# Re-timing of the output-gate reduction, the Strassen left-operand preparation and the mLSTM output stages in the step schedule

A Trainium2 kernel in Tile, reviewed for correctness before it was run.

## The reference

~~~python
import math
import jax, jax.numpy as jnp
from jax import lax
import numpy as np
D_MODEL = 1024
BATCH = 1
SEQ = 256
DEPTH = 1
ATT_HEADS = 8
ATT_HEAD_DIM = D_MODEL // ATT_HEADS
ATT_WIDTH = ATT_HEADS * ATT_HEAD_DIM
MOBA_BLOCK = 256
MOBA_TOPK = 3
Q_CHUNK = 16
REL_BUCKETS = 32
REL_MAX_DIST = 128
ML_HEADS = 4
ML_HEAD_DIM = D_MODEL // ML_HEADS
ML_WIDTH = ML_HEADS * ML_HEAD_DIM
ML_CHUNK = 64
CONV_WIDTH = 4
EPS = 1e-6
NEG_INF = -1e30
SPLIT = [ATT_WIDTH] * 4 + [ML_WIDTH] * 5 + [ML_HEADS, ML_HEADS] + [D_MODEL, D_MODEL]
D_IN = sum(SPLIT)
SPLIT_IDX = tuple(int(i) for i in np.cumsum(SPLIT)[:-1])
kernel_name = 'moba_mlstm_gated_hybrid'
def _rmsnorm(x, w):
    xf = x.astype(jnp.float32)
    y = xf * lax.rsqrt(jnp.mean(xf * xf, axis=-1, keepdims=True) + EPS)
    return (y * w.astype(jnp.float32)).astype(x.dtype)
def _rel_bucket(dist):
    max_exact = REL_BUCKETS // 2
    n = jnp.maximum(dist, 0)
    nf = jnp.maximum(n, 1).astype(jnp.float32)
    large = max_exact + (jnp.log(nf / max_exact) / math.log(REL_MAX_DIST / max_exact)
                         * (REL_BUCKETS - max_exact)).astype(jnp.int32)
    large = jnp.minimum(large, REL_BUCKETS - 1)
    return jnp.where(n < max_exact, n, large)
def _moba_attention(q, k, v, rel_bias):
    B, H, S, d = q.shape
    nb = -(-S // MOBA_BLOCK)
    s_pad = nb * MOBA_BLOCK
    topk = min(MOBA_TOPK, nb)
    pad = ((0, 0), (0, 0), (0, s_pad - S), (0, 0))
    kp = jnp.pad(k, pad)
    vp = jnp.pad(v, pad)
    k_blocks = kp.reshape(B, H, nb, MOBA_BLOCK, d)
    v_blocks = vp.reshape(B, H, nb, MOBA_BLOCK, d)
    k_mean = jnp.mean(k_blocks.astype(jnp.float32), axis=3)
    bias_hb = rel_bias.T.astype(jnp.float32)
    scale = d ** -0.5
    bi = jnp.arange(B)[:, None, None, None]
    hi = jnp.arange(H)[None, :, None, None]
    hi5 = jnp.arange(H)[None, :, None, None, None]
    blk_ids = jnp.arange(nb)
    offs = jnp.arange(MOBA_BLOCK)
    def chunk(start):
        qc = lax.dynamic_slice_in_dim(q, start, Q_CHUNK, axis=2).astype(jnp.float32)
        qpos = start + jnp.arange(Q_CHUNK)
        qblk = start // MOBA_BLOCK
        gate = jnp.einsum('bhqd,bhnd->bhqn', qc, k_mean)
        gate = jnp.where(blk_ids < qblk, gate, NEG_INF)
        _, idx = lax.top_k(gate, topk)
        sel_ok = idx < qblk
        k_sel = k_blocks[bi, hi, idx]
        v_sel = v_blocks[bi, hi, idx]
        kpos_sel = idx[..., None] * MOBA_BLOCK + offs
        bias_sel = bias_hb[hi5, _rel_bucket(qpos[:, None, None] - kpos_sel)]
        logit_sel = jnp.einsum('bhqd,bhqkjd->bhqkj', qc, k_sel) * scale + bias_sel
        logit_sel = jnp.where(sel_ok[..., None], logit_sel, NEG_INF)
        logit_sel = logit_sel.reshape(B, H, Q_CHUNK, topk * MOBA_BLOCK)
        own_start = qblk * MOBA_BLOCK
        k_own = lax.dynamic_slice_in_dim(kp, own_start, MOBA_BLOCK, axis=2)
        v_own = lax.dynamic_slice_in_dim(vp, own_start, MOBA_BLOCK, axis=2)
        dist_own = qpos[:, None] - (own_start + offs)[None, :]
        bias_own = bias_hb[:, _rel_bucket(dist_own)]
        logit_own = jnp.einsum('bhqd,bhjd->bhqj', qc, k_own) * scale + bias_own
        logit_own = jnp.where(dist_own >= 0, logit_own, NEG_INF)
        p = jax.nn.softmax(jnp.concatenate([logit_sel, logit_own], axis=-1), axis=-1)
        p_sel = p[..., :topk * MOBA_BLOCK].reshape(B, H, Q_CHUNK, topk, MOBA_BLOCK)
        p_own = p[..., topk * MOBA_BLOCK:]
        o = (jnp.einsum('bhqkj,bhqkjd->bhqd', p_sel, v_sel)
             + jnp.einsum('bhqj,bhjd->bhqd', p_own, v_own))
        return o.astype(q.dtype)
    starts = jnp.arange(S // Q_CHUNK) * Q_CHUNK
    out = lax.map(chunk, starts)
    return jnp.moveaxis(out, 0, 2).reshape(B, H, S, d)
def _causal_dwconv(u, w, b):
    y = lax.conv_general_dilated(u, w[:, None, :].astype(u.dtype), (1,), [(CONV_WIDTH - 1, 0)],
                                 dimension_numbers=('NWC', 'WIO', 'NWC'),
                                 feature_group_count=u.shape[-1])
    return y + b.astype(u.dtype)
def _mlstm_chunkwise(q, k, v, ig, fg):
    B, NH, S, dh = q.shape
    L = ML_CHUNK
    nc = S // L
    def to_chunks(t):
        return jnp.moveaxis(t.reshape((B, NH, nc, L) + t.shape[3:]), 2, 0)
    logf = jax.nn.log_sigmoid(fg)
    causal = jnp.tril(jnp.ones((L, L), dtype=bool))
    def step(carry, xs):
        C, n, m = carry
        qc, kc, vc, igc, lfc = xs
        b = jnp.cumsum(lfc, axis=-1)
        log_d = jnp.where(causal, b[..., :, None] - b[..., None, :] + igc[..., None, :], -jnp.inf)
        m_t = jnp.maximum(b + m[..., None], jnp.max(log_d, axis=-1))
        d_mat = jnp.exp(log_d - m_t[..., None])
        inter = jnp.exp(b + m[..., None] - m_t)
        s = jnp.einsum('bhtd,bhsd->bhts', qc, kc) * d_mat
        num = (inter[..., None] * jnp.einsum('bhtd,bhde->bhte', qc, C)
               + jnp.einsum('bhts,bhse->bhte', s, vc))
        den = inter * jnp.einsum('bhtd,bhd->bht', qc, n) + jnp.sum(s, axis=-1)
        h = num / jnp.maximum(jnp.abs(den), jnp.exp(-m_t))[..., None]
        b_last = b[..., -1]
        w_log = b_last[..., None] - b + igc
        m_new = jnp.maximum(b_last + m, jnp.max(w_log, axis=-1))
        decay = jnp.exp(b_last + m - m_new)
        w_s = jnp.exp(w_log - m_new[..., None])
        C_new = decay[..., None, None] * C + jnp.einsum('bhs,bhsd,bhse->bhde', w_s, kc, vc)
        n_new = decay[..., None] * n + jnp.einsum('bhs,bhsd->bhd', w_s, kc)
        return (C_new, n_new, m_new), h
    init = (jnp.zeros((B, NH, dh, dh), jnp.float32),
            jnp.zeros((B, NH, dh), jnp.float32),
            jnp.zeros((B, NH), jnp.float32))
    _, hs = lax.scan(step, init, (to_chunks(q), to_chunks(k), to_chunks(v),
                                  to_chunks(ig), to_chunks(logf)))
    return jnp.moveaxis(hs, 0, 2).reshape(B, NH, S, dh)
def _hybrid_layer(x, c, w_ada, b_ada, norm_w, w_in, q_norm_w, k_norm_w, rel_bias, conv_w, conv_b,
                  b_igate, b_fgate, ml_norm_w, w_att_proj, w_ml_proj, w_out):
    B, S, _ = x.shape
    f32 = jnp.float32
    ada = c @ w_ada + b_ada
    shift, scale, gate = jnp.split(ada[:, None, :], 3, axis=-1)
    h = _rmsnorm(x, norm_w) * (1 + scale) + shift
    (qa, ka, va, za, qm, km, vm, zm, om, ig, fg, ga, gm) = jnp.split(h @ w_in, SPLIT_IDX, axis=-1)
    def heads(t, nh):
        return t.reshape(B, S, nh, -1).transpose(0, 2, 1, 3)
    def merge(t):
        return t.transpose(0, 2, 1, 3).reshape(B, S, -1)
    qa = _rmsnorm(heads(qa, ATT_HEADS), q_norm_w)
    ka = _rmsnorm(heads(ka, ATT_HEADS), k_norm_w)
    ya = merge(_moba_attention(qa, ka, heads(va, ATT_HEADS), rel_bias))
    ya = (ya * jax.nn.silu(za)) @ w_att_proj
    qk = jax.nn.silu(_causal_dwconv(jnp.concatenate([qm, km], axis=-1), conv_w, conv_b))
    qm, km = jnp.split(qk, 2, axis=-1)
    hm = _mlstm_chunkwise(heads(qm, ML_HEADS).astype(f32),
                          heads(km, ML_HEADS).astype(f32) * (ML_HEAD_DIM ** -0.5),
                          heads(vm, ML_HEADS).astype(f32),
                          (ig + b_igate).astype(f32).transpose(0, 2, 1),
                          (fg + b_fgate).astype(f32).transpose(0, 2, 1))
    hm = jax.nn.sigmoid(heads(om, ML_HEADS).astype(f32)) * hm
    hm = _rmsnorm(hm, ml_norm_w.reshape(ML_HEADS, 1, ML_HEAD_DIM))
    ym = (merge(hm).astype(x.dtype) * jax.nn.silu(zm)) @ w_ml_proj
    y = jax.nn.sigmoid(ga) * ya + jax.nn.sigmoid(gm) * ym
    return x + gate * (y @ w_out)
def setup_inputs(seed: int = 0) -> dict:
    key = jax.random.key(seed)
    ks = jax.random.split(key, 18)
    f32 = jnp.float32
    def nrm(k, shape, s):
        return jax.random.normal(k, shape, f32) * s
    D = D_MODEL
    return {
        'x': nrm(ks[0], (BATCH, SEQ, D), 1.0),
        'c': nrm(ks[1], (BATCH, D), 1.0),
        'w_ada': nrm(ks[2], (DEPTH, D, 3 * D), 0.5 * D ** -0.5),
        'b_ada': nrm(ks[3], (DEPTH, 3 * D), 0.02),
        'norm_w': 1.0 + nrm(ks[4], (DEPTH, D), 0.02),
        'w_in': nrm(ks[5], (DEPTH, D, D_IN), D ** -0.5),
        'q_norm_w': 1.0 + nrm(ks[6], (DEPTH, ATT_HEAD_DIM), 0.02),
        'k_norm_w': 1.0 + nrm(ks[7], (DEPTH, ATT_HEAD_DIM), 0.02),
        'rel_bias': nrm(ks[8], (REL_BUCKETS, ATT_HEADS), 0.5),
        'conv_w': nrm(ks[9], (DEPTH, CONV_WIDTH, 2 * ML_WIDTH), CONV_WIDTH ** -0.5),
        'conv_b': nrm(ks[10], (DEPTH, 2 * ML_WIDTH), 0.02),
        'b_igate': nrm(ks[11], (DEPTH, ML_HEADS), 0.1),
        'b_fgate': jnp.linspace(3.0, 6.0, ML_HEADS, dtype=f32)[None, :] + nrm(ks[12], (DEPTH, ML_HEADS), 0.1),
        'ml_norm_w': 1.0 + nrm(ks[13], (DEPTH, ML_WIDTH), 0.02),
        'w_att_proj': nrm(ks[14], (DEPTH, ATT_WIDTH, D), ATT_WIDTH ** -0.5),
        'w_ml_proj': nrm(ks[15], (DEPTH, ML_WIDTH, D), ML_WIDTH ** -0.5),
        'w_out': nrm(ks[16], (DEPTH, D, D), D ** -0.5),
    }
def reference(x, c, w_ada, b_ada, norm_w, w_in, q_norm_w, k_norm_w, rel_bias, conv_w, conv_b,
              b_igate, b_fgate, ml_norm_w, w_att_proj, w_ml_proj, w_out):
    for l in range(DEPTH):
        x = _hybrid_layer(x, c, w_ada[l], b_ada[l], norm_w[l], w_in[l], q_norm_w[l], k_norm_w[l],
                          rel_bias, conv_w[l], conv_b[l], b_igate[l], b_fgate[l], ml_norm_w[l],
                          w_att_proj[l], w_ml_proj[l], w_out[l])
    return x
_drawn_inputs = setup_inputs
def setup_inputs(seed=0):
    import zlib
    import numpy as np
    out = dict(_drawn_inputs(seed))
    spreads = {}
    factors = {'b_ada': 3.751,
     'norm_w': 8.0,
     'q_norm_w': 8.0,
     'k_norm_w': 8.0,
     'rel_bias': 2.821,
     'conv_b': 8.0,
     'b_igate': 8.0,
     'ml_norm_w': 8.0}
    for name, (base, spread) in spreads.items():
        noise = np.random.default_rng([zlib.crc32(name.encode()), seed]).standard_normal(out[name].shape)
        drawn = base * np.exp(spread * noise) if base else spread * noise
        out[name] = __import__('jax').numpy.asarray(drawn.astype(out[name].dtype))
    for name, factor in factors.items():
        out[name] = (out[name] * factor).astype(out[name].dtype)
    return out
~~~

## The kernel before

This version passed the check below.

Parts that the change does not touch are left out, as marked.

~~~python
import math
from contextlib import ExitStack
import concourse.bass as bass
import concourse.tile as tile
from concourse import mybir
from concourse._compat import with_exitstack
from concourse.masks import make_identity
F32 = mybir.dt.float32
F32R = mybir.dt.float32r
AF = mybir.ActivationFunctionType
OP = mybir.AluOpType
AX = mybir.AxisListType
D = 1024
S = 256
KT = 8
AH, AD = 8, 128
MH, MD = 4, 256
EPS = 1e-6
NEG = -1e30
BUCKETS = 32
RING, WS_AT = 1152, 80
COL = dict(qa=0, ka=1024, va=2048, za=3072, qm=4096, km=5120, vm=6144, zm=7168, om=8192,
           ig=9216, fg=9220, ga=9224, gm=10248)
D_IN = 11272
P_NW, P_SH, P_SC, P_GT, NPRM = 0, 8, 16, 24, 32
P_CB, P_CW, P_ML, P_QN, P_KN, P_G, NPRM2 = 0, 16, 80, 88, 89, 90, 91
P1_LOADS = "A0 W0 A1 W1 A2 W2 A3 W3 A4 W4 A5 W5 A6 W6 A7 W7".split()
P1_STEPS = ("R0 R1 R2 R3 K5 T0 t0 T1 T2 C0 w0 U0 H0 G0 B0 P0 x0 z0 y0 t2 B1 t1 L1 c1 a1 w1 k1 v0 Q0 q0 n0 T3 m0 "
            + "".join(f"b{k} i{k} U{k} j{k} G{k} x{k} " + ("t3 " if k == 2 else "") + f"L2 c{k + 1} z{k} y{k} a{k + 1} "
                      f"w{k + 1} k{k + 1} v{k} e{k} " for k in range(1, 7))
            + "b7 i7 U7 j7 G7 x7 z7 y7 v7 P7 Q7 q7 N7 M7").split()
WARM = 1
KX = 248
NR = 1536 + KX + 8
def rel_bucket_starts():
    first, ratio = BUCKETS // 2, math.log(128 / (BUCKETS // 2))
    out = []
    for dist in range(S):
        if dist < first:
            out.append(dist)
        else:
            out.append(min(first + int(math.log(dist / first) / ratio * (BUCKETS - first) + 1e-9),
                           BUCKETS - 1))
    return out
@with_exitstack
def tile_hybrid(ctx: ExitStack, tc: tile.TileContext, x, c, params, params2, rel_t, w_row, ada_mod, ada_gate,
                w_in, w_att_proj, w_ml_proj, w_out, out):
    nc = tc.nc
    PS = bass.MemoryType.PSUM
# ... lines 50 to 55 left out
    consts = ctx.enter_context(tc.tile_pool(name="consts", bufs=1))
    rawp = ctx.enter_context(tc.tile_pool(name="rawp", bufs=6))
    dram = ctx.enter_context(tc.tile_pool(name="dram", bufs=1, space=bass.MemoryType.DRAM))
    ctx.enter_context(tc.manual_schedule())
    ident = consts.tile([128, 128], F32, name="ident")
    ones = consts.tile([128, 128], F32, name="ones")
    prm = consts.tile([128, NPRM], F32, name="prm")
    prm2 = consts.tile([128, NPRM2], F32, name="prm2")
    relT = consts.tile([AH, BUCKETS], F32, name="relT")
    rvec = consts.tile([AH, 384], F32, name="rvec")
    hTh = consts.tile([128, KT, S], F32R, name="hTh")
    hTl = consts.tile([128, KT, S], F32R, name="hTl")
    Ab = consts.tile([128, KT], F32, name="Ab")
    Bb = consts.tile([128, KT], F32, name="Bb")
    b1 = consts.tile([128, KT], F32, name="b1")
    mhalf = consts.tile([128, 16], F32, name="mhalf")
    qns = consts.tile([128, 1], F32, name="qns")
    ssx = consts.tile([128, 2], F32, name="ssx")
    rsx = consts.tile([128, 2], F32, name="rsx")
    rvd = dram.tile([32, AH, 384], F32, name="rvd")
    bgt = prm2[:36, P_G:P_G + 1]
    p1 = ExitStack()
    ph = p1.enter_context(tc.tile_pool(name="ph1", bufs=1, reuse_waits="tile"))
    pp = p1.enter_context(tc.tile_pool(name="ps1", bufs=1, space=PS))
    xt = ph.tile([128, 2, D], F32, name="xt")
    xnT = ph.tile([128, KT, S], F32, name="xnT")
# ... lines 82 to 92 left out
    def load_ada(k):
        t = ph.tile([128, 2, D], F32, name="adat", bufs=4)
# ... lines 95 to 97 left out
    def load_row(k):
        t = rawp.tile([128, 2048], F32, name="raw")
        for c0, c1 in ((0, 512), (512, NR)) if k < 4 else ((0, NR),):
            nc.sync.dma_start(t[:, c0:c1], w_row[k, :, c0:c1])
        wrow[k] = t
# ... lines 103 to 107 left out
    def modulation_sum(k, s):
        if s:
            sums[k] = ph.tile([128, 2], F32, name="sums", bufs=2)
# ... lines 111 to 117 left out
    def modulate(k, parts="ij"):
# ... lines 119 to 123 left out
        hf[k] = ph.tile([128, S], F32, name="hf", bufs=2)
# ... lines 125 to 127 left out
    def split_hi(k, c0, c1, copy=nc.scalar.copy):
        if k not in wsp:
            wsp[k] = (ph.tile([128, NR], F32R, name="wrh", bufs=3), ph.tile([128, NR], F32R, name="wrl", bufs=3))
# ... lines 131 to 135 left out
    def mm_row(k, ch, passes=(0, 1, 2)):
        h, l = wsp[k]
        n = 512 if ch < 3 else NR - 1536
        cs = slice(ch * 512, ch * 512 + n)
        ops = ((hTh, h), (hTl, h), (hTh, l)) if ch else ((hTh, h), (hTh, l), (hTl, h))
        for i in passes:
            a, b = ops[i]
# ... lines 143 to 147 left out
    def next_loads(n):
        while n and lp[0] < len(P1_LOADS):
            (load_ada if P1_LOADS[lp[0]][0] == "A" else load_row)(int(P1_LOADS[lp[0]][1]))
            lp[0] += 1
            n -= 1
    next_loads(4)
    diag = ph.tile([128, 2, 128], F32, name="diag")
    sq = ph.tile([128, 2, D], F32, name="sq")
    cb = ph.tile([128, D], F32, name="cb")
    pp.tile([128, 512], F32, name="aux1")
    pp.tile([128, 1024], F32, name="pm1")
    pp.tile([128, 512], F32, name="pg")
    pw = pp.tile([128, 2, 512], F32, name="warm", tag="pm0")
# ... lines 161 to 164 left out
    pc = [pp.tile([128, 512], F32, name="pc0", tag="pg"), pp.tile([128, D], F32, name="pc1", tag="pm2")]
# ... lines 166 to 180 left out
    def x_transposes(kp):
        pa = pp.tile([128, 2, 256], F32, name="xps", tag=("pm1", "aux1", "pg", "aux1")[kp])
# ... lines 183 to 192 left out
    def open_banks(last):
        if last:
            pm[3] = pp.tile([128, 2, NR - 1536], F32, name="pg")
        for i in () if last else (0, 1, 2):
            pm[i] = pp.tile([128, 2, 512], F32, name=f"pm{i}", tag=f"pm{i}")
# ... lines 198 to 211 left out
    for step in P1_STEPS:
# ... lines 213 to 215 left out
        else:
            dict(C=modulation, H=modulate, R=rel_prep, K=keep_clock, T=x_transposes, t=x_copy, B=open_banks,
                 w=lambda k: split_hi(k, 0, 512), x=lambda k: split_hi(k, 512, 1024), y=lambda k: split_hi(k, 1024, NR),
                 U=lambda k: split_low(k, nc.vector, 0, 512), z=lambda k: split_low(k, nc.vector, 512, 1024),
# ... lines 220 to 222 left out
                 P=lambda k: mm_row(k, 0), Q=lambda k: mm_row(k, 1, (0, 1)), q=lambda k: mm_row(k, 1, (2,)),
                 N=lambda k: mm_row(k, 2), M=lambda k: mm_row(k, 3),
# ... lines 225 to 228 left out
    STRASSEN = ('zm', 'om')
    def seg(kind, src, c0, name, stat=None):
        if name in STRASSEN:
            chunks.append(dict(kind="str", src=src, c0=c0, half=0, n=512, name=name, stat=stat))
            return
# ... lines 234 to 237 left out
    seg("ws", win, COL["za"], "za")
    seg("ws", win, COL["qm"], "qm")
    seg("ws", win, COL["km"], "km")
    seg("ws", watt, 0, "att", "ya")
    seg("tok", win, COL["zm"], "zm")
    seg("tok", win, COL["vm"], "vm")
    seg("tok", win, COL["om"], "om")
    seg("ws", win, COL["ga"], "ga")
    seg("ws", win, COL["gm"], "gm")
    seg("ws", wml, 0, "ml", "ym")
    seg("tok", wout, 0, "out", "y")
    NCH = len(chunks)
    C, step0, owner = {}, [], []
    for i, ch in enumerate(chunks):
        C[ch["name"], ch["half"]] = i
        step0.append(len(owner))
        owner.extend([i] * (14 if ch["kind"] == "str" else 4))
    NG = len(owner)
    for nm in STRASSEN:
        C[nm, 1] = C[nm, 0]
    def start(name, half=0):
        return step0[C[name, half]]
    def done(name, half):
        return step0[C[name, half]] + (14 if name in STRASSEN else 4)
    loads = []
    raw_of = {}
# ... lines 264 to 267 left out
    def raw_tile():
        return rawp.tile([128, 2048], F32, name="raw")
# ... lines 270 to 290 left out
    NSINGLE = 3
    GSEG = ("gm", "gm", "ml", "ml")
    gate_loads = []
    blocks = {}
    for i, ch in enumerate(chunks):
        if i < NSINGLE:
            for q in range(2):
# ... lines 298 to 305 left out
        elif ch["half"] == 0:
            for _ in range(GSEG.count(ch["name"])):
                gate_loads.append(add_load(mk_pair(ada_gate, 0, len(gate_loads))))
            for kp in range(4):
# ... lines 310 to 325 left out
    hl = ctx.enter_context(tc.tile_pool(name="hl", bufs=1, reuse_waits="tile"))
    ps = ctx.enter_context(tc.tile_pool(name="ps", bufs=1, space=PS, reuse_waits="tile"))
    SL = {}
    FREE = {'s2': 112, 's1': 96, 's4': 48}
    def free(tag):
        if tag in FREE:
            hl.tile([128, FREE.pop(tag)], F32, name="free_" + tag, bufs=1)
    def slot(tag, shape, dt, name):
        free(tag)
        return hl.tile(shape, dt, name=name, tag=tag, bufs=1)
    def aux(shape):
        return ps.tile(shape, F32, name="aux", bufs=4)
    whl = {}
    HB = 5
    pool_lo = set()
    for nm in ("qm", "km"):
        for hf in range(2):
            pool_lo.update((done(nm, hf) + 3, done(nm, hf) + 4))
    def split(g, between=()):
        ch = chunks[owner[g]]
        if ch["kind"] == "str":
            j = g - step0[owner[g]]
            w = form(ch["name"], j // 2)[:, 2 * (j % 2):2 * (j % 2) + 2]
        else:
            li, ks, cs = raw_of[g]
            w = rawt[li][:, ks, cs]
        n = ch["n"]
        at0 = WS_AT if ch["kind"] == "ws" else 0
        h = hl.tile([128, RING], F32R, name="wh", bufs=HB)[:, at0:at0 + 1024].rearrange("p (k n) -> p k n", k=2)[:, :, 0:n]
        l = hl.tile([128, RING], F32R, name="wl", bufs=HB)[:, at0:at0 + 1024].rearrange("p (k n) -> p k n", k=2)[:, :, 0:n]
        nc.scalar.copy(h, w)
        for fn, a in between:
            fn(*a)
        e = nc.gpsimd if g in pool_lo else nc.vector
        e.tensor_tensor(l, w, h.bitcast(F32), op=OP.subtract)
        whl[g] = (h, l)
# ... lines 362 to 366 left out
    T = {}
# ... lines 368 to 385 left out
    def left_sums():
        Sh = hl.tile([128, 48 + 4 * 512], F32R, name="Sh")[:, 48:].rearrange("p (s k m) -> p s k m", s=4, k=4)
        Sl = hl.tile([128, 4 * 512], F32R, name="Sl").rearrange("p (s k m) -> p s k m", s=4, k=4)
# ... lines 389 to 397 left out
        T["Sh"], T["Sl"], T["lsum"] = Sh, Sl, r
    def left_split(i):
        nc.scalar.copy(T["Sh"][:, i], T["lsum"][:, i])
        nc.gpsimd.tensor_tensor(T["Sl"][:, i], T["lsum"][:, i], T["Sh"][:, i].bitcast(F32), op=OP.subtract)
# ... lines 402 to 407 left out
    def str_evac(ci, p):
        ch, (ba, bb) = chunks[ci], mmt[ci]
        put = PIECE[ch["name"]]
        if p == 0:
            T["pa"] = hl.tile([128, 2, 512], F32, name="pa", tag="scr", bufs=2)
# ... lines 413 to 417 left out
        elif p == 3:
            T["pu"] = hl.tile([128, 2, 512], F32, name="pu", tag="scr", bufs=2)
# ... lines 420 to 424 left out
        elif p == 5:
            nc.vector.tensor_tensor(T["pa"][:, 0], ba[:, 1], T["pu"][:, 0], op=OP.add)
            put(T["pa"][:, 0], 1, 0)
        else:
            nc.vector.tensor_tensor(T["pu"][:, 0], bb[:, 0], T["pu"][:, 0], op=OP.subtract)
            put(T["pu"][:, 0], 0, 1)
# ... lines 431 to 434 left out
    def put_om(v, t, h):
        if "om" not in T:
            T["om"] = slot("s2", [128, 2, D], F32, "omt")
        nc.scalar.activation(T["om"][:, t, h * 512:h * 512 + 512], v, AF.Sigmoid)
    def put_vm(v, t, h):
        if "vm" not in T:
# ... lines 441 to 447 left out
    PIECE = dict(zm=put_zm, om=put_om, vm=put_vm)
    def qk_evac(ps_t, which, half, c0=0, n=512):
        if which + "t" not in T:
            T[which + "t"] = slot("s0" if which == "q" else "s1", [128, 2, 2, 512], F32, which + "t")
            T[which + "T"] = slot("s2" if which == "q" else "s3", [128, AH, S], F32, which + "T")
        nc.scalar.copy(T[which + "t"][:, half, :, c0:c0 + n], ps_t[:, :, 0:n])
    def qk_ms(which, half):
        sqt = hl.tile([128, 2, 512], F32, name="sqt", tag="scr", bufs=2)
        nc.scalar.activation(sqt, T[which + "t"][:, half], AF.Square)
        ms = hl.tile([128, 8], F32, name="ms", bufs=4)
# ... lines 458 to 464 left out
    def qk_T(which, half):
        tok, dst = T[which + "t"], T[which + "T"]
        sc = qns if which == "q" else prm2[:, P_KN:P_KN + 1]
        for h0 in (4 * half, 4 * half + 2):
            pa = aux([128, 2, 256])
# ... lines 470 to 474 left out
    def bias_read():
        L = 384
# ... lines 477 to 483 left out
    def gates_evac():
        gt = hl.tile([128, 2, 2, 32], F32, name="gt")
# ... lines 486 to 488 left out
    def gates_0():
        G = slot("s6", [36, 8, S], F32, "G")
# ... lines 491 to 496 left out
    def gates_1():
        G = T["G"]
# ... lines 499 to 505 left out
    def gates_2():
        G = T["G"]
        nc.scalar.activation(G[f, 3], G[f, 2], AF.Ln)
    def gates_3():
        G = T["G"]
# ... lines 511 to 514 left out
    def gates_copy():
        G = T["G"]
        nc.scalar.copy(G[0:4, 1], G[f, 5])
    def gates_4():
        G = T["G"]
        nc.vector.tensor_tensor_scan(G[0:4, 3], G[0:4, 1], G[0:4, 2], 0.0, op0=OP.add, op1=OP.add)
        GE = hl.tile([36, S], F32, name="GE")
# ... lines 522 to 525 left out
    def gates_5():
        G = T["G"]
# ... lines 528 to 530 left out
        T["md"] = dram.tile([4, S], F32, name="md")
        nc.sync.dma_start(T["md"], G[0:4, 5])
    def gates_6():
        NM = hl.tile([128, MH, 384], F32, name="NM")
# ... lines 535 to 538 left out
    def gates_7():
        NM = T["NM"]
# ... lines 541 to 544 left out
    def gates_T():
# ... lines 546 to 548 left out
        gc = hl.tile([128, 2, 36], F32, name="gc")
        nc.vector.tensor_copy(gc, pa[:, :, 0:36])
        T["gc"] = gc
    def gates_D():
        DT = T["NM"]
# ... lines 554 to 556 left out
    def att_qk(h):
# ... lines 558 to 563 left out
        P = hl.tile([128, 384], F32, name="P", bufs=3)
        st = hl.tile([128, 4], F32, name="st", bufs=3)
# ... lines 566 to 580 left out
    def att_PT(h):
        P = T["P", h][0]
# ... lines 583 to 587 left out
    def att_av(h0):
# ... lines 589 to 599 left out
        yf = hl.tile([128, 2, 256], F32, name="yf", tag="scr", bufs=2)
# ... lines 601 to 604 left out
    def ev_va(pt, half):
        if half == 0:
            T["va"] = slot("s4", [128, 2, D], F32, "vat")
        nc.scalar.copy(T["va"][:, :, half * 512:half * 512 + 512], pt)
    def ev_za(pt, half):
        if half == 0:
            T["za"] = slot("s0", [128, AH, S], F32, "zat")
        nc.scalar.activation(T["za"][:, 4 * half:4 * half + 4], pt, AF.Silu)
    def conv(pt, half, nm, q):
        if nm not in T:
            T[nm] = slot("s3" if nm == "qm" else "s0", [128, KT, S], F32, nm + "T")
        base = (0 if nm == "qm" else 8) + 4 * half
        ii = (2 * q, 2 * q + 1)
        def col(r):
            return prm2[:, r:r + 1]
        for i in ii:
            nc.scalar.activation(T[nm][:, 4 * half + i], pt[:, i], AF.Identity, scale=col(P_CW + 48 + base + i),
                                 bias=col(P_CB + base + i))
        for j in (2, 1, 0):
            sh = 3 - j
            for i in ii:
                d = T[nm][:, 4 * half + i, sh:]
                nc.vector.scalar_tensor_tensor(d, pt[:, i, :S - sh], col(P_CW + 16 * j + base + i), d,
                                               op0=OP.mult, op1=OP.add)
    def conv_silu(half, nm, q):
        d = T[nm][:, 4 * half + 2 * q:4 * half + 2 * q + 2]
        nc.scalar.activation(d, d, AF.Silu)
    def ev_att(pt, half):
        if half == 0:
            T["att"] = slot("s4", [128, KT, S], F32, "attT")
        nc.scalar.copy(T["att"][:, 4 * half:4 * half + 4], pt)
    def ev_zm(pt, half):
        if half == 0:
            T["zm"] = slot("s1", [128, 2, D], F32, "zmt")
        nc.scalar.activation(T["zm"][:, :, half * 512:half * 512 + 512], pt, AF.Silu)
    def ev_vm(pt, half):
        if half == 0:
            T["vm"] = slot("s0", [128, 2, MH, MD + 2], F32R, "vaug")
            T["vml"] = slot("s6", [128, 2, MH, MD], F32R, "vml")
            nc.gpsimd.tensor_copy(T["vm"][:, :, :, MD:MD + 2],
                                  ones[:, 0:16].rearrange("p (t h n) -> p t h n", t=2, h=MH))
        v, hs = pt.rearrange("p t (h d) -> p t h d", d=MD), slice(2 * half, 2 * half + 2)
        nc.scalar.copy(T["vm"][:, :, hs, 0:MD], v)
        nc.vector.tensor_tensor(T["vml"][:, :, hs], v, T["vm"][:, :, hs, 0:MD].bitcast(F32), op=OP.subtract)
    def ev_om(pt, half):
        if half == 0:
            T["om"] = slot("s2", [128, 2, D], F32, "omt")
        nc.scalar.activation(T["om"][:, :, half * 512:half * 512 + 512], pt, AF.Sigmoid)
    def ev_ga(pt, half):
        if half == 0:
            T["ga"] = slot("s5", [128, KT, S], F32, "gat")
        v = T["ga"][:, 4 * half:4 * half + 4]
        nc.scalar.activation(v, pt, AF.Sigmoid)
        nc.gpsimd.tensor_tensor(v, v, T["att"][:, 4 * half:4 * half + 4], op=OP.mult)
    def ev_gm(pt, half):
        if half == 0:
            T["gm"] = slot("s1", [128, KT, S], F32, "gmt")
        nc.scalar.activation(T["gm"][:, 4 * half:4 * half + 4], pt, AF.Sigmoid)
    def ev_ml(pt, half):
        if half == 0:
            T["yh"], T["yl"] = hTh, hTl
        for q in range(2):
            ks = slice(4 * half + 2 * q, 4 * half + 2 * q + 2)
            yf = hl.tile([128, 2, 256], F32, name="yf", tag="scr", bufs=2)
            nc.vector.tensor_tensor(yf, pt[:, 2 * q:2 * q + 2], T["gm"][:, ks], op=OP.mult)
            nc.vector.tensor_tensor(yf, yf, T["ga"][:, ks], op=OP.add)
            nc.scalar.copy(T["yh"][:, ks], yf)
            nc.vector.tensor_tensor(T["yl"][:, ks], yf, T["yh"][:, ks].bitcast(F32), op=OP.subtract)
    def ml_scores(h):
        qm, km = T["qm"], T["km"]
        pa = aux([128, 384])
        for kt in range(2):
            ct = 2 * h + kt
            nc.tensor.matmul(pa[:, 0:256], km[:, ct, 0:128], qm[:, ct, :], start=kt == 0, stop=kt == 1)
        for kt in range(2):
            ct = 2 * h + kt
            nc.tensor.matmul(pa[:, 256:384], km[:, ct, 128:256], qm[:, ct, 128:256], start=kt == 0, stop=kt == 1)
        nc.vector.scalar_tensor_tensor(T["NM"][:, h], pa, MD ** -0.5, T["NM"][:, h], op0=OP.mult, op1=OP.mult)
        if "SDh" not in T:
            SD = slot("s5", [128, 2, MH, 384], F32R, "SD")
            T["SDh"], T["SDl"] = SD[:, 0], SD[:, 1]
        nc.scalar.copy(T["SDh"][:, h], T["NM"][:, h])
        nc.gpsimd.tensor_tensor(T["SDl"][:, h], T["NM"][:, h], T["SDh"][:, h].bitcast(F32), op=OP.subtract)
    def ml_num(h):
        SDh, SDl, vm, vml, so = T["SDh"], T["SDl"], T["vm"], T["vml"], T["om"]
        if "den" not in T:
            T["den"] = hl.tile([128, 2, MH], F32, name="den")
            T["ssq"] = hl.tile([128, 2, MH], F32, name="ssq")
        for t in range(2):
            pa = aux([128, MD + 2])
            for s in range(t + 1):
                cs = slice(256, 384) if s else slice(t * 128, t * 128 + 128)
                nc.tensor.matmul(pa, SDh[:, h, cs], vm[:, s, h, :], start=s == 0, stop=False)
                nc.tensor.matmul(pa[:, 0:MD], SDh[:, h, cs], vml[:, s, h, :], start=False, stop=False)
                nc.tensor.matmul(pa, SDl[:, h, cs], vm[:, s, h, :], start=False, stop=s == t)
            u = so[:, t, h * MD:(h + 1) * MD]
            nc.vector.tensor_tensor(u, pa[:, 0:MD], u, op=OP.mult)
            nc.scalar.activation(T["den"][:, t, h:h + 1], pa[:, MD:MD + 1], AF.Abs)
            sqm = hl.tile([128, MD], F32, name="sqm", bufs=2)
            nc.scalar.activation(sqm, u, AF.Square, accum_out=T["ssq"][:, t, h:h + 1])
    def ml_y(hp):
        hs = slice(2 * hp, 2 * hp + 2)
        so, sz = T["om"], T["zm"]
        em = T["gc"][:, :, 32 + 2 * hp:34 + 2 * hp]
        r = hl.tile([128, 2, 2], F32, name="r", bufs=2)
        f = hl.tile([128, 2, 2], F32, name="f", bufs=2)
        nc.vector.tensor_tensor(r, T["den"][:, :, hs], em, op=OP.max)
        nc.vector.reciprocal(r, r)
        nc.vector.tensor_tensor(f, T["ssq"][:, :, hs], r, op=OP.mult)
        nc.vector.tensor_tensor(f, f, r, op=OP.mult)
        nc.gpsimd.tensor_scalar(f, f, 1.0 / MD, EPS, op0=OP.mult, op1=OP.add)
        nc.gpsimd.tensor_tensor(f, f, mhalf[:, 0:4].rearrange("p (a b) -> p a b", a=2), op=OP.pow)
        nc.gpsimd.tensor_tensor(f, f, r, op=OP.mult)
        for t in range(2):
            for hh in range(2):
                h = 2 * hp + hh
                u = so[:, t, h * MD:(h + 1) * MD]
                nc.vector.scalar_tensor_tensor(u, u, f[:, t, hh:hh + 1], sz[:, t, h * MD:(h + 1) * MD],
                                               op0=OP.mult, op1=OP.mult)
    def ml_T(kp):
        if kp == 0:
            T["ymh"] = slot("s0", [128, KT, S], F32R, "ymh")
            T["yml"] = slot("s3", [128, KT, S], F32R, "yml")
        pa = aux([128, 2, 256])
        for kk in range(2):
            for t in range(2):
                k = 2 * kp + kk
                nc.tensor.transpose(pa[:, kk, t * 128:(t + 1) * 128], T["om"][:, t, k * 128:(k + 1) * 128], ident)
        for kk in range(2):
            k = 2 * kp + kk
            wcol = prm2[:, P_ML + k:P_ML + k + 1]
            nc.scalar.activation(T["ymh"][:, k], pa[:, kk], AF.Copy, scale=wcol)
            nc.vector.scalar_tensor_tensor(T["yml"][:, k], pa[:, kk], wcol, T["ymh"][:, k].bitcast(F32),
                                           op0=OP.mult, op1=OP.subtract)
    def gate_init():
        T["cb"] = slot("bias", [128, D], F32, "cbg")
        T["gcol"] = hl.tile([128, KT], F32, name="gcol")
        nc.scalar.dma_start(T["cb"], bass.AP(tensor=c.tensor, offset=c.offset, ap=[[0, 128], [1, D]]))
    def gate_acc(j):
        w = rawt[gate_loads[j // 2]][:, j % 2]
        nc.vector.tensor_tensor_reduce(w, w, T["cb"], 1.0, prm[:, P_GT + j:P_GT + j + 1], OP.mult, OP.add,
                                       T["gcol"][:, j:j + 1])
    def gate_write():
        T["gd"] = dram.tile([KT, 128], F32, name="gd")
        nc.sync.dma_start(T["gd"].rearrange("k p -> p k"), T["gcol"])
    def gate_read():
        gd = T["gd"]
        T["gateb"] = slot("s4", [128, D], F32, "gateb")
        nc.sync.dma_start(T["gateb"], bass.AP(tensor=gd.tensor, offset=gd.offset, ap=[[0, 128], [1, D]]))
    def load_x():
        t = raw_tile()
        T["x"] = t.rearrange("p (t d) -> p t d", t=2)
        nc.sync.dma_start(T["x"], x2)
    def ev_out(pt, c0, n, t):
        cs = slice(c0, c0 + n)
        o = hl.tile([128, n], F32, name="o", tag="scr", bufs=2)
        nc.vector.tensor_tensor(o, pt, T["gateb"][:, cs], op=OP.mult)
        nc.vector.tensor_tensor(o, o, T["x"][:, t, cs], op=OP.add)
        nc.sync.dma_start(o2[:, t, cs], o)
    EV = dict(va=ev_va, za=ev_za, att=ev_att,
              zm=ev_zm, vm=ev_vm, om=ev_om, ga=ev_ga, gm=ev_gm, ml=ev_ml)
    at(0, q_scale)
    at(0, qk_evac, pm[2], "k", 0)
    at(0, gates_evac)
    at(0, qk_evac, pm[3], "k", 1, 0, KX)
    at(1, qk_ms, "k", 0)
    at(1, qk_norm, "q", 0)
    at(2, qk_ms, "q", 1)
    at(3, qk_norm, "k", 0)
    at(3, qk_norm, "q", 1)
    at(0, bias_read)
    at(4, gates_0)
    at(6, qk_T, "q", 0)
    at(7, qk_T, "k", 0)
    at(8, qk_T, "q", 1)
    at(7, qk_norm, "k", 1)
    at(10, qk_T, "k", 1)
    for h in range(AH):
        between(10 + h, att_norm, h)
        between(9 + h, att_qk, h)
        at(11 + h, att_PT, h)
        at(9 + h, att_exp, h)
    for step, fn in ((5, gates_1), (8, gates_2), (10, gates_3), (12, gates_copy), (13, gates_4), (15, gates_5),
                     (17, gates_6), (17, gates_T), (18, gates_7), (21, gates_D)):
        at(step, fn)
    for nm in ("qm", "km"):
        for hf in range(2):
            s = done(nm, hf)
            for q in range(2):
                at(s + q, lambda i, *a: conv(mmt[i], *a), C[nm, hf], hf, nm, q)
                at(s + q + 1, conv_silu, hf, nm, q)
    for q in range(2):
        at(done("za", 0) + 1 + q, att_av, 2 * q)
        at(done("za", 1) + 1 + q, att_av, 4 + 2 * q)
    s = done("km", 0)
    at(s + 3, ml_scores, 0)
    at(s + 4, ml_scores, 1)
    s = done("km", 1)
    at(s + 3, ml_scores, 2)
    at(s + 4, ml_scores, 3)
    at(start("ga"), gate_init)
    gate_left = {}
    for q, nm in enumerate(GSEG):
        s = start(nm) - 4 + 2 * (q % 2)
        at(s, gate_acc, 2 * q)
        at(s + 1, gate_acc, 2 * q + 1)
        gate_left[s + 1] = gate_loads[q]
    at(start("ml"), gate_write)
    at(start("ml") + 2, gate_read)
    at(start("qm"), left_sums)
    for i, j in enumerate((2, 0, 3, 1)):
        at(start("qm") + 1 + i, left_split, j)
    for nm in STRASSEN:
        s = start(nm)
        for w, u, g in ((0, 0, -8), (3, 0, -6), (1, 0, -5), (2, 0, -3), (4, 0, 1)):
            at(s + g, sum_forms, nm, w, u)
    for hp in range(2):
        s = done("om", hp) + (4 * hp if "om" in STRASSEN else 0)
        at(s + 1, ml_num, 2 * hp)
        at(s + 2, ml_num, 2 * hp + 1)
        at(s + 3, ml_y, hp)
        at(s + 7, ml_T, 2 * hp)
        at(s + 8, ml_T, 2 * hp + 1)
    A = HB - 1
    cons = {}
    for li, g in last_use.items():
        cons.setdefault(g, []).append(li)
    consumed = set()
    mmt = {}
    def pump():
        n = 0
        while n in consumed:
            n += 1
        issue(n + 6)
    ps.tile([128, 512], F32, name="aux", bufs=4)
    early = {1: [(qk_evac, (pm[0], "q", 0))], 3: [(qk_evac, (pm[1], "q", 1)), (qk_ms, ("q", 0))]}
    stat = dict(ya=("yah", "yal"), ym=("ymh", "yml"), y=("yh", "yl"))
    for g in range(A):
        split(g)
        for fn, a in early.get(g, []):
            fn(*a)
        consumed.update(li for li in cons.get(g, []) if li not in gate_loads)
    pump()
    for g in range(NG):
        ci = owner[g]
        kp = g - step0[ci]
        ch = chunks[ci]
        if ch["kind"] == "str" and kp and kp % 2 == 0:
            str_evac(ci, kp // 2 - 1)
        if g + A < NG:
            split(g + A, hooks_between.get(g, []))
            consumed.update(li for li in cons.get(g + A, []) if li not in gate_loads)
        if kp == 0:
            if ci > 0:
                pc = chunks[ci - 1]
                if pc["name"] == "ka":
                    qk_evac(mmt[ci - 1], "k", 1, KX, 512 - KX)
                    qk_ms("k", 1)
                elif pc["kind"] == "str":
                    str_evac(ci - 1, 6)
                elif pc["name"] in EV:
                    EV[pc["name"]](mmt[ci - 1], pc["half"])
                elif pc["name"] == "out":
                    for t in range(2):
                        ev_out(mmt[ci - 1][:, t], pc["half"] * 512, 512, t)
            sh = [128, 4, 256] if ch["kind"] == "ws" else [128, 2, 512]
            if ch["kind"] == "str":
                mmt[ci] = [ps.tile(sh, F32, name="mm", bufs=2) for _ in range(2)]
            elif ci < NCH - 1:
                mmt[ci] = ps.tile(sh, F32, name="mm", bufs=2)
        for fn, a in hooks.get(g, []):
            fn(*a)
        if g in gate_left:
            consumed.add(gate_left[g])
        pump()
        if g == NG - 8:
            load_x()
        sh_, sl_ = (hTh, hTl) if ch["stat"] is None else (T[stat[ch["stat"]][0]], T[stat[ch["stat"]][1]])
        wh, wl = whl[g]
        if ci == NCH - 1:
            continue
        if ch["kind"] == "str":
            p, ba, bb = kp // 2, *mmt[ci]
            o = (ba[:, 0], ba[:, 1], ba[:, 0], bb[:, 1], bb[:, 0], ba[:, 1], bb[:, 0])[p]
            for kk in range(2):
                k = 2 * (kp % 2) + kk
                a, b = left(p, k)
                nc.tensor.matmul(o, a, wh[:, kk], start=k == 0 and p in (0, 1, 3, 4), stop=False, skip_group_check=True)
                nc.tensor.matmul(o, a, wl[:, kk], start=False, stop=False, skip_group_check=True)
                nc.tensor.matmul(o, b, wh[:, kk], start=False, stop=k == 3, skip_group_check=True)
            continue
        for kk in range(2):
            k = 2 * kp + kk
            first, last = k == 0, k == KT - 1
            if ch["kind"] == "tok":
                for t in range(2):
                    a, b = sh_[:, k, t * 128:(t + 1) * 128], sl_[:, k, t * 128:(t + 1) * 128]
                    o = mmt[ci][:, t, 0:ch["n"]]
                    nc.tensor.matmul(o, a, wh[:, kk], start=first, stop=False)
                    nc.tensor.matmul(o, a, wl[:, kk], start=False, stop=False)
                    nc.tensor.matmul(o, b, wh[:, kk], start=False, stop=last)
            else:
                for i in range(4):
                    cs = slice(i * 128, (i + 1) * 128)
                    o = mmt[ci][:, i]
                    nc.tensor.matmul(o, wh[:, kk, cs], sh_[:, k], start=first and i % 2 == 0, stop=False,
                                     skip_group_check=True)
                    nc.tensor.matmul(o, wh[:, kk, cs], sl_[:, k], start=False, stop=False, skip_group_check=True)
                    nc.tensor.matmul(o, wl[:, kk, cs], sh_[:, k], start=False, stop=last and i % 2 == 1,
                                     skip_group_check=True)
    ci = NCH - 1
    for t, c0, n in ((0, 0, 512), (1, 0, 256), (1, 256, 256)):
        pt = ps.tile([128, n], F32, name="mm", bufs=2)
        for k in range(KT):
            wh, wl = whl[step0[ci] + k // 2]
            wh, wl = wh[:, k % 2, c0:c0 + n], wl[:, k % 2, c0:c0 + n]
            a, b = T["yh"][:, k, t * 128:(t + 1) * 128], T["yl"][:, k, t * 128:(t + 1) * 128]
            nc.tensor.matmul(pt, a, wh, start=k == 0, stop=False)
            nc.tensor.matmul(pt, a, wl, start=False, stop=False)
            nc.tensor.matmul(pt, b, wh, start=False, stop=k == KT - 1)
        ev_out(pt, 512 + c0, n, t)
_OUTS = [((1, 256, 1024), 'float32')]
def _lay_out(x, c, w_ada, b_ada, norm_w, w_in, q_norm_w, k_norm_w, rel_bias, conv_w, conv_b, b_igate, b_fgate,
             ml_norm_w, w_att_proj, w_ml_proj, w_out):
    import numpy as np
    params = np.zeros((128, NPRM), x.dtype)
    params2 = np.zeros((128, NPRM2), x.dtype)
    for p, col, a in ((params, P_NW, norm_w), (params, P_SH, b_ada), (params2, P_CB, conv_b),
                      (params2, P_ML, ml_norm_w), (params2, P_QN, q_norm_w), (params2, P_KN, k_norm_w),
                      (params2, P_CW, conv_w)):
        a = a.reshape(-1, 128).T
        p[:, col:col + a.shape[1]] = a
    params2[0:4, P_G] = b_igate[0]
    params2[32:36, P_G] = b_fgate[0]
    w_row = np.concatenate([w_in[0, :, :1536 + KX], w_in[0, :, COL["ig"]:COL["ig"] + 8]], axis=1).reshape(KT, 128, NR)
    ada_mod = w_ada[0, :, :2 * D].reshape(D, 2, KT, 128).transpose(2, 1, 3, 0)
    ada_gate = w_ada[0, :, 2 * D:].reshape(D, KT, 128).transpose(2, 1, 0)
    return dict(x=x, c=c.reshape(1, D), params=params, params2=params2, rel_t=rel_bias.T, w_row=w_row, ada_mod=ada_mod, ada_gate=ada_gate,
                w_in=w_in, w_att_proj=w_att_proj, w_ml_proj=w_ml_proj, w_out=w_out)
def kernel(**inputs):
    import numpy as _np
    import concourse.bacc as _bacc
    import concourse.tile as _tile
    from concourse import mybir as _mybir
    from concourse.bass_utils import run_bass_kernel_spmd as _run
    nc = _bacc.Bacc("TRN2", target_bir_lowering=False, num_devices=1, dynamic_dma_scratch_size=2048)
    arrays, args = {}, []
    for name, a in _lay_out(**{k: _np.asarray(v) for k, v in inputs.items()}).items():
        a = _np.ascontiguousarray(a)
        arrays[f"in_{name}_dram"] = a
        args.append(nc.dram_tensor(f"in_{name}_dram", a.shape, _mybir.dt.from_np(a.dtype), kind="ExternalInput").ap())
    for i, (shape, dtype) in enumerate(_OUTS):
        dt = _mybir.dt.from_np(_np.dtype(dtype))
        args.append(nc.dram_tensor(f"out_{i}_dram", shape, dt, kind="ExternalOutput").ap())
    with _tile.TileContext(nc) as tc:
        tile_hybrid(tc, *args)
    r = _run(nc, [arrays], core_ids=[0])
    return r.results[0]["out_0_dram"]
~~~

## The change

The change spreads side work more evenly over the main matmul steps. The eight gate reductions run back to back from the second half of `ga`, so the gate vector is written to DRAM and broadcast well before the output projection. The Strassen left sums start two steps earlier and their four splits come every fourth step. The mLSTM numerator, normalisation and transpose stages move two steps later, away from the end of the `om` evacuation.

~~~diff
--- before.py
+++ after.py
@@ -801,26 +801,26 @@
     at(s + 4, ml_scores, 1)
     s = done("km", 1)
     at(s + 3, ml_scores, 2)
     at(s + 4, ml_scores, 3)
-    at(start("ga"), gate_init)
+    at(start("ga") - 2, gate_init)
     gate_left = {}
-    for q, nm in enumerate(GSEG):
-        s = start(nm) - 4 + 2 * (q % 2)
+    for q in range(4):
+        s = start("ga") + 4 + 2 * q
         at(s, gate_acc, 2 * q)
         at(s + 1, gate_acc, 2 * q + 1)
         gate_left[s + 1] = gate_loads[q]
-    at(start("ml"), gate_write)
-    at(start("ml") + 2, gate_read)
-    at(start("qm"), left_sums)
+    at(start("gm") + 4, gate_write)
+    at(start("gm") + 6, gate_read)
+    at(start("qm") - 2, left_sums)
     for i, j in enumerate((2, 0, 3, 1)):
-        at(start("qm") + 1 + i, left_split, j)
+        at(start("qm") + 2 + 4 * i, left_split, j)
     for nm in STRASSEN:
         s = start(nm)
         for w, u, g in ((0, 0, -8), (3, 0, -6), (1, 0, -5), (2, 0, -3), (4, 0, 1)):
             at(s + g, sum_forms, nm, w, u)
     for hp in range(2):
-        s = done("om", hp) + (4 * hp if "om" in STRASSEN else 0)
+        s = done("om", hp) + (2 + 4 * hp if "om" in STRASSEN else 0)
         at(s + 1, ml_num, 2 * hp)
         at(s + 2, ml_num, 2 * hp + 1)
         at(s + 3, ml_y, hp)
         at(s + 7, ml_T, 2 * hp)
~~~

## The check

The check is the build for the chip, then a run in the instruction-level simulator with its race detector on. The run must end, and the outputs must be finite and agree with the reference within bounds. The ways it can end:

A. it passes
B. a data race: two accesses to the same memory (SBUF, PSUM or DRAM) that nothing orders, a PSUM bank conflict among them
C. a semaphore race: a wait that different increments can meet, or an increment or clear that is not ordered with a wait and can change what the wait sees
D. deadlock or hang: instructions wait on each other for ever, whether the build finds the cycle, the simulator stops, or the run times out
E. NaN or inf turns up in an output or on the way
F. wrong values: finite, but they differ from the reference by more than the check allows
G. a read of memory that was never written or still holds another tile's data, or an access out of bounds
H. the build refuses the kernel: no space, an operand or instruction that the hardware rules do not allow, or a check of the builder such as low-precision accumulation
I. the chip stops the program with an error

## The review, before the run

**Step numbers.** With 4 steps per ordinary half and 14 per Strassen chunk, the order gives `qm` 20, `km` 28, `att` 36, `zm` 44, `vm` 58, `om` 66, `ga` 80 to 87, `gm` 88 to 95, `ml` 96 and `out` 104.

**Gate loads: safe.** Call the first `ga` load b. Then gate loads 0 and 1 are b+4 and b+5, `gm` is b+6 to b+9, and gate loads 2 and 3 are b+10 and b+11.
- At step 87 everything through b+5 is consumed, so `issue(n + 6)` covers loads up to b+11.
- `gate_acc(4)` at step 88 therefore finds its raw tile, and six live loads match `bufs=6`.

**Gate vector: safe.** `gate_write` at 92 follows `gate_acc(7)` at 91. `gate_read` at 94 takes `s4` after `ev_ga` half 1 at 88, the last reader of `att`. `gate_init` at 78 takes `bias` after the last `om` split at 75.

**Left sums: probably safe.** `left_sums` moves from 20 to 18, and the splits move from 21–24 to 22, 26, 30 and 34. The last split precedes both SD in `s5` (35) and the first `zm` form (36). The home of `lsum` is not shown, which leaves some doubt.

**Later mLSTM stages: safe on their own.**
- `ml_T(0)` at 89 takes `s0` after `ml_num(3)` at 88, the last reader of `vm`.
- `ml_T(3)` at 94 precedes `ml` at 96.
- `ml_y(1)` at 89 precedes `ev_gm` at 92, which reuses `s1`.
- Formulas and shapes do not change.

**Least trusted: `s5` together with the four `aux` banks.** SD and ga share one slot: `SD = slot("s5", ...)` and `T["ga"] = slot("s5", ...)`, with `bufs=1`. `ev_ga` half 0 runs at step 84, before that step's hooks. Its ScalarE Sigmoid is the first write of ga, so it must wait until every SD reader has finished. The last of these are the `ml_num(3)` matmuls.

The old version already wrote ga before SD's last read in program order, but it could finish:
- `ml_num` ran at 81, 82, 85 and 86, and each call takes two `aux` tiles out of `bufs=4`.
- `ml_num(2)` and `ml_num(3)` reused the banks of `ml_num(0)` and `ml_num(1)`.
- The ScalarE `AF.Abs` reads of those banks came before step 84. TensorE could run ahead to 86 while ScalarE waited at `ev_ga`.

The new offsets put `ml_num` at 83, 84, 87 and 88. `ml_num(1)` is now a hook of step 84, so its two `AF.Abs` reads stand behind the Sigmoid in ScalarE's stream:
1. The Sigmoid of `ev_ga` half 0 waits for SD's release, which needs the `ml_num(3)` matmuls.
2. `ml_num(0)` and `ml_num(1)` fill four `aux` tiles. `ml_num(2)` can take only the two that `ml_num(0)` freed.
3. `ml_num(3)` needs two more. The banks of `ml_num(1)` and `ml_num(2)` are both waiting for an `AF.Abs` on ScalarE.
4. Those `AF.Abs` instructions are queued behind the Sigmoid.

The cycle closes, whichever free bank the allocator picks. No spare bank exists: four `aux` plus two two-bank `mm` tiles fill the eight that the Trainium skill's "PSUM — Partial Sum Buffer" gives. The same page says ScalarE's queue is strict FIFO, so the chip would not step over the blocked Sigmoid.

The remaining question is whether the scheduler may move the `AF.Abs` ahead. `tc.manual_schedule()` and the hand placement through `split(..., between)` indicate that each engine keeps the written order. If so, the build should report a deadlock over slots. If ScalarE work may be reordered, the version should pass.

**Chances.** A 0.18, B 0.01, C 0.01, D 0.73, E 0.01, F 0.02, G 0.02, H 0.02, I 0.00.

Forecast: D

## The result

The version deadlocked.

~~~text
DeadlockException: Deadlock detected!
Tile gat_2831 (needed by I-2832, InstActivation from kernel.py::657) is waiting for a slot of tag 's5' of pool 'hl' (bufs=1); all of that tag's slots are held by SD_1891.
Tile raw_2897 (needed by I-2898, InstDMACopy from kernel.py::282) is waiting for a slot of tag 'raw' (without tag= or offset=, a tile's tag is its name) of pool 'rawp' (bufs=6); all of that tag's slots are held by raw_2626, raw_2628, raw_2690, raw_2720, raw_2750, raw_2801.
Tile aux_3010 (needed by I-3011, InstMatmult from kernel.py::697) is waiting for a slot of tag 'aux' (without tag= or offset=, a tile's tag is its name) of pool 'ps' (bufs=4); all of that tag's slots are held by aux_2836, aux_2844, aux_2957, aux_2965.
If the tiles on a line above must be live at the same time, raise bufs= for their tag or give some of them another tag.
  line 959, in kernel: with _tile.TileContext(nc) as tc:
~~~

## The repair

A later version passed the same check. Against the failing version:

~~~diff
--- before.py
+++ after.py
@@ -813,19 +813,25 @@
     at(start("gm") + 6, gate_read)
     at(start("qm") - 2, left_sums)
     for i, j in enumerate((2, 0, 3, 1)):
         at(start("qm") + 2 + 4 * i, left_split, j)
     for nm in STRASSEN:
         s = start(nm)
         for w, u, g in ((0, 0, -8), (3, 0, -6), (1, 0, -5), (2, 0, -3), (4, 0, 1)):
             at(s + g, sum_forms, nm, w, u)
     for hp in range(2):
-        s = done("om", hp) + (2 + 4 * hp if "om" in STRASSEN else 0)
+        s = done("om", hp)
+        if "om" in STRASSEN:
+            for i in range(2):
+                at(s + 1 + hp + max(hp, i), ml_num, 2 * hp + i)
+                at(s + 8 + 4 * hp, ml_T, 2 * hp + i)
+            at(s + 3 + 2 * hp, ml_y, hp)
+            continue
         at(s + 1, ml_num, 2 * hp)
         at(s + 2, ml_num, 2 * hp + 1)
         at(s + 3, ml_y, hp)
         at(s + 7, ml_T, 2 * hp)
         at(s + 8, ml_T, 2 * hp + 1)
     A = HB - 1
     cons = {}
     for li, g in last_use.items():
         cons.setdefault(g, []).append(li)
~~~

## Why

**Step numbers.** `done("om", hp)` is 80 for both values of `hp`. The changed line `s = done("om", hp) + (2 + 4 * hp if "om" in STRASSEN else 0)` gives `s` 82 and 86. That puts `ml_num` at steps 83, 84, 87 and 88, where it had been at 81, 82, 85 and 86.

Step 84 opens the second `ga` chunk, so it runs `ev_ga` for half 0. `EV[...]` is called before that step's hooks.

**Code order.** Numbers can be counted from the code, since every tile and instruction takes one.
- `SD_1891` is first written by `ml_scores(0)` at step 35.
- `ml_num(0)` runs at step 83 and uses two `aux` tiles.
- Step 84: `gat_2831`, the Sigmoid I-2832, the GpSimd multiply 2833, the `mm` tile 2834, `gate_acc(0)` at 2835, then `ml_num(1)`.
- `ml_num(1)` begins with `aux_2836`. Its first trip takes eight numbers (tile, three matmuls, multiply, Abs, `sqm` tile, Square), so its second tile is `aux_2844`.
- `ml_num(2)` at step 87 has `aux_2957` and `aux_2965`, again eight apart.
- `ml_num(3)` at step 88 begins with `aux_3010`.

**The cycle.**
1. gat and SD share `slot("s5", ...)` with one slot. The waiter I-2832 comes after the holder's first write but before its last reads.
2. Those last reads are the `SDh`/`SDl` matmuls of `ml_num(3)`.
3. `ml_num(3)` needs an `aux` slot. All four are held by `ml_num(1)` and `ml_num(2)`.
4. Those tiles end with an `AF.Abs` read on ScalarE. In code order it stands behind I-2832, which waits for SD.

The `raw` line is best read as a consequence. ScalarE also makes the weight copies in `split`, so every split from step 85 on is stuck. VectorE stops at the step-85 split's subtract, with `gate_acc(1)`, the last reader of the first gate load, behind it, and raw tiles are not given back. The load code and the exact load are in lines left out.

**Why the earlier version built.** It too wrote gat before SD's last reads. However, `ml_num(0)` and `ml_num(1)`, at 81 and 82, had their Abs reads ahead of the Sigmoid. They freed four `aux` slots, and TensorE could finish `ml_num(2)` and `ml_num(3)` while ScalarE waited.

**The repair.** `at(s + 1 + hp + max(hp, i), ml_num, 2 * hp + i)`, with `s` back at 80, puts `ml_num` at 81, 82, 83 and 83. Every read of SD now stands before step 84 in code order, and so does every Abs that frees an `aux` slot. This is a cure: the old arrangement of writing gat before SD's last use is gone altogether.

The `ml_y` line (steps 83 and 85) keeps each `ml_y` after its pair of `ml_num`. The `ml_T` line (steps 88 and 92) only re-times the transposes. Neither breaks the cycle, and `continue` merely skips the non-Strassen path.

The re-timed gate reduction, `left_sums` and `left_split` stay as in the failing version, and the repaired version passes, so they are not the fault.

**Not settled.** Dropping only the `2 +` should also build, by the count above; not run. More `aux` buffers are no way out, because four banks of `aux` and two two-bank `mm` tiles fill all eight.

## On a chip

The build refused this version, so nothing reached a chip. If the same order and waits were issued, it should hang there too, because the Trainium skill's "PSUM — Partial Sum Buffer" says ScalarE's queue is strict FIFO and matmuls start and complete in program order; that is an inference from the page and the code, not run.

## The review in hindsight

The forecast was right, and the tool's message matches its mechanism. The deciding step was to place `ml_num(1)` against the Sigmoid: "`ml_num(1)` is now a hook of step 84, so its two `AF.Abs` reads stand behind the Sigmoid in ScalarE's stream". From there the count of four `aux` slots closed the cycle. The four holders in the message are the two tiles each of `ml_num(1)` and `ml_num(2)`, as the review said.

It also asked why the earlier version could finish although it had the same overlap on `s5`. That comparison separated a survivable overlap from a fatal one.

The doubt it kept, whether ScalarE's Abs might be moved ahead, is settled for this build: the message shows no such escape.

One small omission: VectorE stops as well. The subtract in `split` at step 85 needs the weight copy stuck behind the Sigmoid, so `ml_num(2)`'s multiply, which also reads the `aux` tiles, is held too. This does not alter the result. Calling the gate loads safe was borne out, since the repair keeps them and passes.

## What to carry to other kernels

When a hook moves by a few steps, list every slot whose new tile is first written before the old tile's last read in code order. For each one, check that the remaining readers can finish without anything queued behind the blocked write on its engine. Count the buffers those readers need, and ask which engine frees each. An overlap that builds today may rest only on spare buffers freed before the blocked write.
